# Two-layer gated trunk with attention, memory attention and spatial gating

A Trainium2 kernel in Tile, and a series of changes to it. Each change is traced through the code, then its result is given.

Each of the two layers normalises 1024 tokens, projects them with a seven-product block multiplication, runs three branches and adds their projected sum back to the residual. Every fp32 operand is split into a high and a low part, and `mm3` issues three matmuls per term into PSUM banks, while the scalar engine, the vector engine and GpSimd make the splits and the elementwise work. `in_proj` walks `seq` step by step, prepares weight operands `AHEAD` steps early, and advances at most two side generators (`tables`, `qkv`, `spatial_consts`, `spatial`) after each step. SBUF tiles come from tagged pools such as `s8`, `wt`, `raw` and `b2`, and intermediate results pass between phases through tiles of the `dram` pool. Tracked reads and writes of tiles order the engines and DMAs, and issue-order tokens keep the matmuls and the weight casts in code order.

## The inputs

The reference program's inputs, by name, type and shape:

~~~text
x: float32 [1, 1024, 1024]
mem: float32 [1, 256, 1024]
norm_g: float32 [2, 1024]
w_in: float32 [2, 1024, 6912]
q_norm_g: float32 [2, 64]
k_norm_g: float32 [2, 64]
sg_ln_g: float32 [2, 512]
sg_ln_b: float32 [2, 512]
w_s: float32 [2, 4, 128, 128]
b_s: float32 [2, 4, 128]
mem_norm_g: float32 [2, 1024]
w_mem_kv: float32 [2, 1024, 1024]
w_br: float32 [2, 3, 512, 1024]
w_out: float32 [2, 1024, 1024]
final_g: float32 [1024]
~~~

## The kernel

This version passes the check below. Parts that the changes do not touch are left out, as marked.

~~~python
from contextlib import ExitStack
import concourse.bass as bass
import concourse.tile as tile
from concourse import mybir
from concourse.masks import make_identity
from concourse._compat import with_exitstack
F32 = mybir.dt.float32
F32R = mybir.dt.float32r
AF = mybir.ActivationFunctionType
ALU = mybir.AluOpType
AX = mybir.AxisListType
PSUM = bass.MemoryType.PSUM
P = 128
T = 1024
D = 1024
NT = T // P
KT = D // P
DEPTH = 2
EPS = 1e-6
GRID_W = 64
MEM = 256
NB = 3
IN_W = 6912
Q0, K0, V0, ZA0, UB0, VB0, ZB0, QM0, ZM0, G0 = 0, 512, 640, 768, 1280, 1792, 2304, 2816, 3328, 3840
MOVING = {1: "b11", 2: "b21", 3: "b22", 4: "t4", 5: "t1", 6: "t2", 7: "t3"}
PLACE = {1: -1, 6: 1, 2: 2, 7: 4, 5: 5, 4: 7, 3: 10}
EARLY = 4
AHEAD = 7
LEAD = 3
@with_exitstack
def trunk(ctx, tc, x_in, mem, norm_g, w_in, q_norm_g, k_norm_g, sg_ln_g, sg_ln_b, w_s, b_s,
          mem_norm_g, w_mem_kv, w_br, w_out, final_g, rope_t, out):
    nc = tc.nc
    const = ctx.enter_context(tc.tile_pool(name="const", bufs=1))
    slp = ctx.enter_context(tc.tile_pool(name="slp", bufs=15))
    wp = ctx.enter_context(tc.tile_pool(name="wp", bufs=8))
    rawp = ctx.enter_context(tc.tile_pool(name="rawp", bufs=2))
    b2p = ctx.enter_context(tc.tile_pool(name="b2p", bufs=18))
    sm = ctx.enter_context(tc.tile_pool(name="sm", bufs=4))
    dram = ctx.enter_context(tc.tile_pool(name="dram", bufs=1, space=bass.MemoryType.DRAM))
    ps_t = ctx.enter_context(tc.tile_pool(name="ps_t", bufs=2, space=PSUM))
    ps_m = ctx.enter_context(tc.tile_pool(name="ps_m", bufs=1, space=PSUM))
    def slab(shape=(P, 4, 512), dt=F32R):
        return slp.tile(list(shape), dt, name="s8", tag="s8")
    def wt(shape=(P, 4, 256), dt=F32R):
        return wp.tile(list(shape), dt, name="wt", tag="wt")
    def b2(dt=F32, shape=(P, 512)):
        return b2p.tile(list(shape), dt, name="b2", tag="b2")
    wide = [None]
    def psS(dt=F32):
        return wide[0].tile([P, 1024], dt, name="psS", tag="psS")
    def psB(dt=F32):
        return wide[0].tile([P, 512], dt, name="psB", tag="psB")
    scope = [ctx.enter_context(ExitStack())]
    def banks(n):
        scope[0].close()
        wide[0] = scope[0].enter_context(tc.tile_pool(name="ps%d" % n, bufs=n, space=PSUM, reuse_waits="tile"))
    def psT(dt=F32):
        return ps_t.tile([P, 512], dt, name="psT", tag="psT")
    def psM(dt=F32):
        return ps_m.tile([P, 512], dt, name="psM", tag="psM")
    def psA(dt=F32):
        return ps_m.tile([P, 512], dt, name="psA", tag="psA")
    def f32(ap):
        return ap.bitcast(F32)
    def pe(op):
        tc.stamp_issue_order_token(op.ins, "pe")
    def dma(out, in_):
        nc.sync.dma_start(out=out, in_=in_)
    def put_out(out, in_):
        nc.scalar.dma_start(out=out, in_=in_)
    eye = b2()[:, :P]
    make_identity(nc, eye)
    identr = const.tile([P, P], F32R, name="identr")
    nc.vector.tensor_copy(identr, eye)
    ident = f32(identr)
    mhalf = const.tile([P, 8], F32, name="mhalf")
    nc.vector.memset(mhalf, -0.5)
    def dt_(name, shape):
        return dram.tile(list(shape), F32, name=name)
    x_mid = dt_("x_mid", (T, D))
    def mm3(ps, sh, sl, mh, ml, start, stop, skip=False):
        pe(nc.tensor.matmul(ps, sh, mh, start=start, stop=False, skip_group_check=skip))
        pe(nc.tensor.matmul(ps, sh, ml, start=False, stop=False, skip_group_check=skip))
        pe(nc.tensor.matmul(ps, sl, mh, start=False, stop=stop, skip_group_check=skip))
    def turn(out, in_, idn=None):
        pe(nc.tensor.transpose(out, in_, ident if idn is None else idn))
    def split(h, l, src, scale=None, lo=None):
        lo = lo or nc.vector
        if scale is None:
            nc.scalar.copy(h, src)
            lo.tensor_tensor(out=l, in0=src, in1=f32(h), op=ALU.subtract)
        else:
            nc.scalar.activation(h, src, AF.Copy, scale=scale)
            return nc.vector.scalar_tensor_tensor(out=l, in0=src, scalar=scale, in1=f32(h),
                                                  op0=ALU.mult, op1=ALU.subtract)
    def rstd_of(ss, n, width):
        r = sm.tile([P, n], F32, name="rstd", tag="rstd%d" % n)
        with tc.high_priority(offset=300):
            nc.gpsimd.tensor_scalar(out=r, in0=ss, scalar1=1.0 / width, scalar2=EPS, op0=ALU.mult, op1=ALU.add)
            nc.gpsimd.tensor_tensor(out=r, in0=r, in1=mhalf[:, :n], op=ALU.pow)
        return r
    def rms_rows(x, gb, out=None):
        dump = wt((P, D), F32)
        ss = sm.tile([P, 1], F32, name="ss", tag="ss1")
        nc.scalar.activation(dump, x, AF.Square, accum_out=ss)
        r = rstd_of(ss, 1, D)
        nc.vector.scalar_tensor_tensor(out=x if out is None else out, in0=x, scalar=r, in1=gb, op0=ALU.mult, op1=ALU.mult)
    def fetch(src, c0, ncol, nk=KT, k0=0):
        raw = rawp.tile([P, nk, ncol], F32, name="raw", tag="raw")
        dma(raw, src[k0 * P:(k0 + nk) * P, c0:c0 + ncol].rearrange("(k p) n -> p k n", p=P))
        return raw
    def split_w(raw, lo=None):
        w = wt([P, 2] + [int(n) for n in raw.shape[1:]])
        tc.stamp_issue_order_token(nc.scalar.copy(w[:, 0], raw).ins, "cast")
        (lo or nc.gpsimd).tensor_tensor(out=w[:, 1], in0=raw, in1=f32(w[:, 0]), op=ALU.subtract)
        return w[:, 0], w[:, 1]
    kv_d = [dt_("kv_d%d" % l, (4, P, 4, MEM)) for l in range(DEPTH)]
    raw_kv = []
    wanted = [(l, n) for l in range(DEPTH) for n in range(4)]
    def get_kv():
        if wanted:
            l, n = wanted.pop(0)
            raw_kv.append(fetch(w_mem_kv[l], n * 256, 256))
    def memory(l):
        gb = wt((P, D), F32)
        rows = slab((P, 2, D), F32)
        dma(rows[:, 0], mem[0, :P])
        dma(gb, mem_norm_g[l].partition_broadcast(P))
        dma(rows[:, 1], mem[0, P:2 * P])
        yield
        for mt in range(2):
            rms_rows(rows[:, mt], gb)
        mTh, mTl = slab((P, KT, MEM)), slab((P, KT, MEM))
        for mt in range(2):
            for i in range(2):
                pt = psT() if mt == 0 else (psM, psA)[i]()
                for j in range(4):
                    turn(pt[:, j * P:(j + 1) * P], rows[:, mt, (4 * i + j) * P:(4 * i + j + 1) * P])
                m = slice(mt * P, (mt + 1) * P)
                k = slice(4 * i, 4 * i + 4)
                with tc.high_priority(offset=200):
                    split(mTh[:, k, m], mTl[:, k, m], pt.rearrange("p (k t) -> p k t", k=4))
        yield
        for n in range(4):
            raw = raw_kv.pop(0)
            get_kv()
            W = [split_w(raw[:, i:i + 2], nc.vector if i % 4 else nc.gpsimd) for i in range(0, KT, 2)]
            for j in range(2):
                ps = psB()[:, :256]
                c = slice(j * P, (j + 1) * P)
                for kt in range(KT):
                    wh, wl = W[kt // 2]
                    if n < 2:
                        mm3(ps, wh[:, kt % 2, c], wl[:, kt % 2, c], mTh[:, kt], mTl[:, kt], kt == 0, kt == KT - 1)
                    else:
                        mm3(ps, mTh[:, kt, c], mTl[:, kt, c], wh[:, kt % 2], wl[:, kt % 2], kt == 0, kt == KT - 1)
                s = b2(F32R, (P, 2, 256))
                split(s[:, 0], s[:, 1], ps)
                if n < 2:
                    dma(kv_d[l][2 * n + j, :, :2].rearrange("p a m -> p a m"), f32(s))
                else:
                    for h in range(2):
                        dma(kv_d[l][2 * (n - 2) + h, :, 2:, c], f32(s[:, :, h * P:(h + 1) * P]))
            yield
    class Tokens:
        def __init__(self):
            self.ops = {}
            self.later = []
        def get(self, name):
            if name not in self.ops:
                self.ops[name] = slab(), slab()
            return self.ops[name]
        def rest(self):
            return [z[2] for z in sorted(self.later, key=lambda z: (("t3", "t1", "t4").index(z[0]), z[1]))]
        def put(self, y, tt):
            c = slice((tt % 4) * P, (tt % 4 + 1) * P)
            pts = []
            for i in range(2):
                pt = psT()
                for j in range(4):
                    turn(pt[:, j * P:(j + 1) * P], y[:, (4 * i + j) * P:(4 * i + j + 1) * P])
                pts.append(pt.rearrange("p (k t) -> p k t", k=4))
            if tt < 4:
                for i, name in enumerate(("b11", "b21")):
                    h, l = self.get(name)
                    split(h[:, :, c], l[:, :, c], pts[i])
                return
            four = (P, 4, P)
            tensor = nc.vector.tensor_tensor
            with tc.high_priority(offset=200):
                b12 = b2(F32, four)
                nc.scalar.copy(b12, pts[0])
                h, l = self.get("b22")
                split(h[:, :, c], l[:, :, c], pts[1])
                t1, t2, t3, t4 = (b2(F32, four) for _ in range(4))
                b11, b21 = (tuple(f32(z)[:, :, c] for z in self.get(n)) for n in ("b11", "b21"))
                tensor(out=t3, in0=pts[1], in1=b12, op=ALU.subtract)
                tensor(out=t1, in0=b12, in1=b11[0], op=ALU.subtract)
                tensor(out=t1, in0=t1, in1=b11[1], op=ALU.subtract)
                tensor(out=t2, in0=pts[1], in1=t1, op=ALU.subtract)
                h, l = self.get("t2")
                split(h[:, :, c], l[:, :, c], t2, lo=nc.vector)
            tensor(out=t4, in0=b21[0], in1=t2, op=ALU.subtract)
            tensor(out=t4, in0=t4, in1=b21[1], op=ALU.add)
            def part(name, t):
                def step():
                    h, l = self.get(name)
                    split(h[:, :, c], l[:, :, c], t, lo=nc.gpsimd if name == "t4" else nc.vector)
                self.later.append((name, tt, step))
            for name, t in (("t3", t3), ("t1", t1), ("t4", t4)):
                part(name, t)
    def combos(quad):
        a11, a12, a21, a22 = (quad(j, k) for j in range(2) for k in range(2))
        tensor = nc.vector.tensor_tensor
        def part():
            return b2(F32, (P, 4, P))
        def rest():
            s1, s2 = part(), part()
            tensor(out=s1, in0=a21, in1=a22, op=ALU.add)
            tensor(out=s2, in0=s1, in1=a11, op=ALU.subtract)
            yield 6, split_w(s2)
            s3 = part()
            tensor(out=s3, in0=a11, in1=a21, op=ALU.subtract)
            yield 7, split_w(s3)
            s4 = part()
            tensor(out=s4, in0=a12, in1=s2, op=ALU.subtract)
            yield 5, split_w(s1)
            yield 4, split_w(a22)
            yield 3, split_w(s4)
        return a11, a12, rest()
    zbank = [0]
    class Block:
        def __init__(self, use):
            self.use = use
        def product(self, p, w, h):
            def mm(ps, start):
                for k in range(4):
                    mm3(ps, w[0][:, k], w[1][:, k], h[0][:, k], h[1][:, k], start and k == 0, k == 3, skip=True)
            def add(ps, t, o):
                with tc.high_priority(offset=400):
                    nc.vector.tensor_tensor(out=o, in0=ps, in1=t, op=ALU.add)
            if p == 1:
                self.X = psB()
                mm(self.X, True)
                self.c1 = b2()
                with tc.high_priority(offset=400):
                    nc.scalar.copy(self.c1, self.X)
            elif p == 6:
                self.Y = psB()
# ... lines 251 to 270 left out
            else:
                mm(self.Z, False)
                add(self.Z, self.u2, self.u2)
                self.use(0, 1, self.u2, False)
    def half(th):
        return slice(th * 512, (th + 1) * 512)
    class Layer:
        def __init__(self, l):
            def d(name, *shape):
                return dt_(f"{name}{l}", shape)
# ... lines 281 to 288 left out
            self.k = d("k_d", 2, P, 2, T)
            self.v = d("v_d", P, 2, NT, P)
            self.qs = d("qs_d", 2, NT, P, 512)
    def blocks(L):
        def silu2(z):
            t = b2()
            nc.scalar.activation(t, z, AF.Tanh, scale=0.5)
            nc.vector.scalar_tensor_tensor(out=t, in0=t, scalar=1.0, in1=z, op0=ALU.add, op1=ALU.mult)
            return t
        def keep(dst):
            def use(j, th, z, bank):
                if bank:
                    t = b2()
                    nc.scalar.copy(t, z)
                    z = t
                dma(dst[j][:, half(th)], z)
            return use
        def gate(dst):
            def use(j, th, z, bank):
                dma(dst[j][:, half(th)], silu2(z))
            return use
        def both(dst):
            got = {}
            def use(j, th, z, bank):
                got[j, th] = z
                if (0, th) in got and (1, th) in got:
                    a = silu2(got[1, th])
                    u = got[0, th]
                    (nc.gpsimd if th else nc.vector).tensor_tensor(out=a, in0=a, in1=u, op=ALU.mult)
                    dma(dst[:, half(th)], a)
            return use
        def parts(dst):
            def use(j, th, z, bank):
                h, lo = b2(F32R), b2(F32R)
                split(h, lo, z, lo=nc.vector if bank else nc.gpsimd)
                dma(dst[j][:, 0, half(th)], f32(h))
                dma(dst[j][:, 1, half(th)], f32(lo))
            return use
        def logit(dst):
            def use(j, th, z, bank):
                t = b2() if bank else z
                nc.scalar.activation(t, z, AF.Tanh, scale=0.5)
                put_out(dst[j][:, half(th)], t)
            return use
        out = [(K0, V0, keep(L.proj[4:6]))]
        out += [(Q0 + i * 256, Q0 + i * 256 + P, keep(L.proj[2 * i:2 * i + 2])) for i in range(2)]
        out += [(UB0 + f * P, ZB0 + f * P, both(L.uz[f])) for f in range(4)]
        out += [(VB0 + i * 256, VB0 + i * 256 + P, keep(L.proj[6 + 2 * i:8 + 2 * i])) for i in range(2)]
        out += [(ZA0 + i * 256, ZA0 + i * 256 + P, gate(L.za[2 * i:2 * i + 2])) for i in range(2)]
        out += [(QM0 + i * 256, QM0 + i * 256 + P, parts(L.qm[2 * i:2 * i + 2])) for i in range(2)]
        out += [(ZM0 + i * 256, ZM0 + i * 256 + P, gate(L.zm[2 * i:2 * i + 2])) for i in range(2)]
        out += [(G0 + i * 256, G0 + i * 256 + P, logit(L.g[2 * i:2 * i + 2])) for i in range(12)]
        return out
    def in_proj(L, H, between, side, closing):
        todo = blocks(L)
        n = len(todo)
        seq = [(b + j, p) for b in range(0, EARLY, 2) for p in (1, 2) for j in range(2)]
        seq += [(b + j, p) for b in range(0, EARLY, 2) for p in (6, 7, 5, 4, 3) for j in range(2)]
        seq += sorted(((b, p) for b in range(EARLY, n) for p in PLACE), key=lambda z: 7 * z[0] + PLACE[z[1]])
        state = [Block(use) for _, _, use in todo]
        src = w_in[L.l]
        loads = [(todo[b][0], todo[b + 1][0]) for b in range(0, EARLY, 2)] + [z[:2] for z in todo]
        raws, rests, ops = [], {}, {}
        def get_raw():
            if loads:
                cols = loads.pop(0)
                raw = rawp.tile([P, KT, 2, P], F32, name="raw", tag="raw")
                if cols[1] == cols[0] + P:
                    dma(raw.rearrange("p k j n -> p k (j n)"), src[:, cols[0]:cols[0] + 2 * P].rearrange("(k p) n -> p k n", p=P))
                else:
                    for j, c in enumerate(cols):
                        dma(raw[:, :, j], src[:, c:c + P].rearrange("(k p) n -> p k n", p=P))
                raws.append(raw)
        def quad(raw):
            return lambda j, k: raw[:, 4 * k:4 * k + 4, j]
        def operand(b, p):
            if b < EARLY and p < 3:
                o = split_w(quad(raws[0])(b % 2, p - 1), nc.vector)
                if b % 2 and p == 2:
                    raws.pop(0)
                    get_raw()
                return o
            if b not in rests:
                rests[b] = combos(quad(raws.pop(0)))
            if p < 3:
                return split_w(rests[b][p - 1])
            q, o = next(rests[b][2])
            assert q == p
            if p == 4:
                get_raw()
            return o
        get_raw()
        get_raw()
        made = 0
        running = []
        for i, (b, p) in enumerate(seq):
            while made < min(i + 1 + AHEAD, len(seq)):
                ops[seq[made]] = operand(*seq[made])
                made += 1
            state[b].product(p, ops.pop((b, p)), H.get(MOVING[p]))
            between(i)
            while side and side[0][0] <= i:
                running.append([i, side.pop(0)[1]])
            if i == len(seq) - 8:
                closing()
            for r in [r for r in running if r[0] <= i][:2]:
                m = next(r[1], None)
                if m is None:
                    running.remove(r)
                else:
                    r[0] = i + m
        assert not running and not side
    class Rope:
        def __init__(self, v, tab, nh, tt, out, sq):
            self.v, self.nh, self.out, self.sq = v, nh, out, sq
            self.cos, self.sin = tab[:, 0, tt], tab[:, 1, tt]
        def heads(self, t):
            return t.rearrange("p (h d) -> p h d", h=self.nh)
        def begin(self):
            nc.scalar.activation(self.sq, self.v, AF.Square)
            nc.vector.tensor_tensor(out=self.heads(self.out), in0=self.heads(self.v),
                                    in1=self.cos.unsqueeze(1).broadcast_to([P, self.nh, 64]), op=ALU.mult)
        def turn(self):
            nh = self.nh
            ss = sm.tile([P, nh], F32, name="ssq", tag="ssq%d" % nh)
            nc.vector.tensor_reduce(out=ss, in_=self.heads(self.sq), axis=AX.X, op=ALU.add)
            self.r = rstd_of(ss, nh, 64)
            v5 = self.v.rearrange("p (h a s f) -> p h a s f", h=nh, a=2, s=2)
            o5 = self.sq.rearrange("p (h a s f) -> p h a s f", h=nh, a=2, s=2)
            s5 = self.sin.rearrange("p (a s f) -> p a s f", a=2, s=2)
            for s in range(2):
                nc.vector.tensor_tensor(out=o5[:, :, :, s], in0=v5[:, :, :, 1 - s],
                                        in1=s5[:, :, s].unsqueeze(1).broadcast_to([P, nh, 2, 16]), op=ALU.mult)
            nc.vector.tensor_tensor(out=self.out, in0=self.out, in1=self.sq, op=ALU.add)
        def end(self):
            t3 = self.heads(self.out)
            nc.vector.tensor_tensor(out=t3, in0=t3, in1=self.r.unsqueeze(2).broadcast_to([P, self.nh, 64]), op=ALU.mult)
            return t3
    def rope_table(tab, gb, cs, scale):
        nc.vector.scalar_tensor_tensor(out=tab[:, 0], in0=cs[:, 0], scalar=scale, in1=gb.unsqueeze(1).broadcast_to([P, NT, 64]),
                                       op0=ALU.mult, op1=ALU.mult)
        yield 1
        g5 = gb.rearrange("p (a s f) -> p a s f", a=2, s=2)
        c5 = cs[:, 1].rearrange("p t (a s f) -> p t a s f", a=2, s=2)
        o5 = tab[:, 1].rearrange("p t (a s f) -> p t a s f", a=2, s=2)
        for a in range(2):
            for s in range(2):
                nc.vector.scalar_tensor_tensor(out=o5[:, :, a, s], in0=c5[:, :, a, s], scalar=scale,
                                               in1=g5[:, a, 1 - s].unsqueeze(1).broadcast_to([P, NT, 16]), op0=ALU.mult, op1=ALU.mult)
    tabs = [None]
    def tables(l):
        cs = wt((P, 2, NT, 64), F32)
        dma(cs, rope_t)
        t = b2()
        gains = [t[:, i * 64:(i + 1) * 64] for i in range(2)]
        dma(gains[0], k_norm_g[l].partition_broadcast(P))
        dma(gains[1], q_norm_g[l].partition_broadcast(P))
        yield 2
        tab = slab((P, 2, 2, NT, 64), F32)
        tabs[0] = tab[:, 0], tab[:, 1]
        for i, scale in enumerate((1.0, 0.125)):
            yield 1
            yield from rope_table(tab[:, i], gains[i], cs, scale)
    def qkv(L, tt):
        t = slice(tt * P, (tt + 1) * P)
        qt, kt = b2(F32, (P, 4, P)), b2(F32, (P, 2, P))
        dma(qt, L.proj[0:4, :, t].rearrange("f p t -> p f t"))
        dma(kt, L.proj[4:6, :, t].rearrange("f p t -> p f t"))
        yield 4
        pt = psT()
        for f in range(2):
            turn(pt[:, f * P:(f + 1) * P], kt[:, f])
        kr = b2()
        nc.scalar.copy(kr[:, :256], pt[:, :256])
        pt = psT()
        for f in range(4):
            turn(pt[:, f * P:(f + 1) * P], qt[:, f])
        qr = b2()
        nc.scalar.copy(qr, pt)
        yield 1
        v = kr[:, P:2 * P].rearrange("p (g d) -> p g d", g=2)
        vs = b2(F32R, (P, 2, 2, 64))
        nc.scalar.copy(vs[:, :, 0], v)
        tabk, tabq = tabs[0]
        tmp = b2()
# ... lines 474 to 477 left out
        yield 1
        nc.vector.tensor_tensor(out=vs[:, :, 1], in0=v, in1=f32(vs[:, :, 0]), op=ALU.subtract)
        dma(L.v[:, :, tt], f32(vs).rearrange("p g s d -> p g (s d)"))
        q.turn()
# ... lines 482 to 486 left out
        for s in range(2):
            nc.scalar.copy(ks[:, :, 0, s], k)
        qs = [b2(F32R, (P, 4, 2, 64)) for _ in range(2)]
        for g in range(2):
            nc.scalar.copy(qs[g][:, :, 0], q[:, 4 * g:4 * g + 4])
        yield 1
        for s in range(2):
            nc.vector.tensor_tensor(out=ks[:, :, 1, s], in0=k, in1=f32(ks[:, :, 0, s]), op=ALU.subtract)
        for g in range(2):
            nc.vector.tensor_tensor(out=qs[g][:, :, 1], in0=q[:, 4 * g:4 * g + 4], in1=f32(qs[g][:, :, 0]), op=ALU.subtract)
        yield 1
        pt = psT(F32R)
        for g in range(2):
            for i in range(2):
                turn(pt[:, (2 * g + i) * P:(2 * g + i + 1) * P], ks[:, g, i].rearrange("p s d -> p (s d)"), identr)
        o = b2(F32R)
        nc.scalar.copy(o, f32(pt))
        for g in range(2):
            put_out(L.k[g, :, :, t], f32(o[:, g * 256:(g + 1) * 256]).rearrange("p (i t) -> p i t", i=2))
        yield 1
        for g in range(2):
            pt = psT(F32R)
            for h in range(4):
                turn(pt[:, h * P:(h + 1) * P], qs[g][:, h].rearrange("p s d -> p (s d)"), identr)
            o = b2(F32R)
            nc.scalar.copy(o, f32(pt))
            put_out(L.qs[g, tt], f32(o))
            yield 1
    spat = [None]
    def spatial_consts(l):
        c = slab((P, 2048), F32)
        gbb = c[:, :1024].rearrange("p (i n) -> p i n", i=2)
        dma(gbb[:, 0], sg_ln_g[l].partition_broadcast(P))
        dma(gbb[:, 1], sg_ln_b[l].partition_broadcast(P))
        w = b2(F32, (P, 4, P))
        dma(w, w_s[l].rearrange("g p q -> p g q"))
        bs = b2(F32, (P, 4, P))
        dma(bs, b_s[l].partition_broadcast(P))
        yield 2
        pt = psT()
        for g in range(4):
            turn(pt[:, g * P:(g + 1) * P], w[:, g])
        wsT = wt((P, 4, 2, P))
        split(wsT[:, :, 0], wsT[:, :, 1], pt.rearrange("p (g q) -> p g q", g=4))
        spat[0] = gbb, wsT, bs
    def spatial(L, tt):
        t = slice(tt * P, (tt + 1) * P)
        vt, uz = b2(F32, (P, 4, P)), b2(F32, (P, 4, P))
        dma(vt, L.proj[6:10, :, t].rearrange("f p t -> p f t"))
        dma(uz, L.uz[:, :, t].rearrange("f p t -> p f t"))
        yield 6
        gbb, wsT, bs = spat[0]
        v = psT()
        for f in range(4):
            turn(v[:, f * P:(f + 1) * P], vt[:, f])
        st = sm.tile([P, 6], F32, name="st", tag="st")
        nc.vector.bn_stats(st, v)
        mv = sm.tile([P, 2], F32, name="mv", tag="mv")
        nc.vector.bn_aggr(mv, st)
        vn = b2()
        nc.vector.tensor_scalar(out=vn, in0=v, scalar1=mv[:, 0:1], scalar2=None, op0=ALU.subtract)
        r = rstd_of(mv[:, 1:2], 1, 1)
        yield 1
        nc.vector.scalar_tensor_tensor(out=vn, in0=vn, scalar=r, in1=gbb[:, 0], op0=ALU.mult, op1=ALU.mult)
        nc.vector.tensor_tensor(out=vn, in0=vn, in1=gbb[:, 1], op=ALU.add)
        yield 1
        vh, vl = b2(F32R), b2(F32R)
        nc.scalar.copy(vh, vn)
        yield 1
        nc.vector.tensor_tensor(out=vl, in0=vn, in1=f32(vh), op=ALU.subtract)
        yield 1
        m = b2(F32, (P, 4, P))
        for j in range(2):
            mx = psT()
            for g in range(2):
                c = slice((2 * j + g) * P, (2 * j + g + 1) * P)
                o = mx[:, g * 256:(g + 1) * 256]
                pe(nc.tensor.matmul(o, vh[:, c], wsT[:, 2 * j + g], start=True, stop=False))
                pe(nc.tensor.matmul(o[:, :P], vl[:, c], wsT[:, 2 * j + g, 0], start=False, stop=True))
            mx = mx.rearrange("p (g s q) -> p g s q", g=2, s=2)
            mj = m[:, 2 * j:2 * j + 2]
            nc.vector.tensor_tensor(out=mj, in0=mx[:, :, 1], in1=bs[:, 2 * j:2 * j + 2], op=ALU.add)
            nc.vector.tensor_tensor(out=mj, in0=mx[:, :, 0], in1=mj, op=ALU.add)
        nc.vector.tensor_tensor(out=m, in0=m, in1=uz, op=ALU.mult)
        yield 1
        y = b2(F32R, (P, 4, P)), b2(F32R, (P, 4, P))
        nc.scalar.activation(y[0], m, AF.Copy, scale=0.5)
        yield 1
        nc.vector.scalar_tensor_tensor(out=y[1], in0=m, scalar=0.5, in1=f32(y[0]), op0=ALU.mult, op1=ALU.subtract)
        for i in range(2):
            dma(L.yb[:, :, i, t].rearrange("f p t -> p f t"), f32(y[i]))
    def branch(L, n, y, merged, bank=psM, done=lambda d, th: None):
        first = n == 1
        closed = []
        raws = [fetch(w_br[L.l, n], 0, 512, 4)]
        W = {}
        def pieces(d0):
            if d0 < KT and d0 not in W:
                for j in range(2):
                    W[d0 + j] = split_w(raws[d0 // 4][:, :, (d0 % 4 + j) * P:(d0 % 4 + j + 1) * P])
        pieces(0)
        yield
        raws.append(fetch(w_br[L.l, n], 512, 512, 4))
        order = [(d0, th) for d0 in range(0, KT, 2) for th in range(2)]
        if not first:
# ... lines 592 to 620 left out
    def cross(L, after):
        kv = []
        def heads(i):
            s = slab((P, 2, 4, MEM))
            dma(f32(s), kv_d[L.l][2 * i:2 * i + 2].rearrange("h p a m -> p h a m"))
            kv.extend((s[:, 0], s[:, 1]))
# ... lines 627 to 630 left out
        def load(h, th):
            q = b2(F32R), b2(F32R)
            for i in range(2):
                dma(f32(q[i]), L.qm[h][:, i, half(th)])
            return q
        def scores(i, qh, ql):
            h, th = units[i]
            S = psS()
# ... lines 639 to 645 left out
            nm = sm.tile([P, 4], F32, name="nm4", tag="nm4")
# ... lines 647 to 649 left out
            sums = sm.tile([P, 4], F32, name="sums4", tag="sums4")
# ... lines 651 to 657 left out
        def turned(i):
            p = ps.pop(i)
            parts = []
            for mt in range(2):
                pt = psT()
                for j in range(4):
                    turn(pt[:, j * P:(j + 1) * P], p[:, j * MEM + mt * P:j * MEM + (mt + 1) * P])
                parts.append((b2(F32R), b2(F32R)))
                split(*parts[mt], pt)
            return parts
        def values(i, parts):
            h, th = units[i]
            z = b2()
            dma(z, L.zm[h][:, half(th)])
            acc = psA()
            for mt in range(2):
                m = slice(mt * P, (mt + 1) * P)
                mm3(acc, kv[h][:, 2, m], kv[h][:, 3, m], *parts[mt], mt == 0, mt == 1)
            if len(y) == th:
                y.append((slab(), slab()))
            nc.vector.tensor_tensor(out=z, in0=acc, in1=z, op=ALU.mult)
            split(y[th][0][:, h], y[th][1][:, h], z, 0.5)
        def more(n):
            for _ in range(n):
                next(fill, None)
# ... lines 683 to 701 left out
    def attention(L, fill, after):
        kS = []
        V = None
        def keys(g):
            s = slab((P, 2, T))
            dma(f32(s), L.k[g])
            kS.append(s)
        keys(0)
        qSs = {}
        def query(g, tt):
            q = b2(F32R, (P, 4, P))
            dma(f32(q), L.qs[g, tt].rearrange("p (h t) -> p h t", h=4))
            qSs[g, tt] = q
        query(0, 0)
        V = slab((P, 2, NT, P))
# ... lines 717 to 720 left out
        def scores(k, hh):
# ... lines 722 to 724 left out
            S = psS()
# ... lines 726 to 729 left out
            nm = sm.tile([P, 1], F32, name="nm", tag="nm")
# ... lines 731 to 734 left out
            sums = sm.tile([P, 1], F32, name="sums", tag="sums")
# ... lines 736 to 738 left out
        def turned(G):
            k, c = divmod(G, 4)
            pt = psT()
            for j in range(2):
                for h in range(2):
                    kt = 2 * c + j
                    turn(pt[:, (2 * j + h) * P:(2 * j + h + 1) * P], pp[k][:, h, kt * P:(kt + 1) * P])
            chunks[G] = b2(F32R), b2(F32R)
            with tc.high_priority(offset=100):
                split(*chunks[G], pt)
# ... lines 749 to 771 left out
        def finish(f, th):
            s = half(th)
            sz = b2()
            dma(sz, L.za[f][:, s])
            if th not in y:
                y[th] = slab(), slab()
            of = o[f // 2][:, f % 2, s]
            nc.vector.tensor_tensor(out=of, in0=of, in1=sz, op=ALU.mult)
            split(y[th][0][:, f], y[th][1][:, f], of, 0.5)
# ... lines 781 to 810 left out
    def out_proj(L, mT, x_src, half_done, done, after, resident):
        xt = {}
        def load(c):
            W = []
            for k0 in (0, 4):
                raw = fetch(w_out[L.l], c * 512, 512, 4, k0)
                W += [split_w(raw[:, i], nc.vector if i % 2 else nc.gpsimd) for i in range(4)]
            return W
        def rows(i):
            return slice(2 * i * P, (2 * i + 2) * P)
        def pair(i, cs=slice(0, D)):
            xt[i] = slab((P, 2, D), F32)
            dma(xt[i][:, :, cs], x_src[rows(i), cs].rearrange("(i p) d -> p i d", p=P))
        def products(op, tt, W, kts):
            t = slice((tt % 4) * P, (tt % 4 + 1) * P)
            for kt in kts:
                h, l = mT[tt // 4][kt // 4]
                wh, wl = W[kt]
                mm3(op, h[:, kt % 4, t], l[:, kt % 4, t], wh, wl, kt == 0, kt == KT - 1)
        def add(op, x):
            nc.vector.tensor_tensor(out=x, in0=op, in1=x, op=ALU.add)
        W = load(0)
        for th in range(2):
# ... lines 834 to 837 left out
            for i in range(4):
                tt = 4 * th + i
                if resident:
                    xs.append(xt[tt // 2][:, tt % 2, :512])
                else:
                    xs.append(b2())
                    dma(xs[i], x_src[tt * P:(tt + 1) * P, :512])
            ops = [psM(), psA(), psB(), psB()] if th else [psB() for _ in range(4)]
            steps = [(kt, i) for kt in range(KT) for i in range(4)]
            if th:
# ... lines 848 to 856 left out
        W = load(1)
        for tt in range(NT):
            if not resident and tt % 2 == 0:
                pair(tt // 2, slice(512, D))
# ... lines 861 to 868 left out
    H = Tokens()
    gb = wt((P, D), F32)
    x0 = {}
    def take_x(i):
        s = slab((P, 2, D), F32)
        dma(s, x_in[0, 2 * i * P:(2 * i + 2) * P].rearrange("(i p) d -> p i d", p=P))
        x0[2 * i], x0[2 * i + 1] = s[:, 0], s[:, 1]
    def norm_x(tt):
        rms_rows(x0[tt], gb)
    def second_half(H, put):
        done = []
        def between(i):
            if i in (1, 4):
                put(NT - 2 + i // 4)
            for step in [z for z in H.rest() if z not in done][:2 if i > 2 else 0]:
                done.append(step)
                step()
        return between
    def put_x(tt):
        H.put(x0.pop(tt), tt)
    mems = [memory(0), memory(1)]
    next(mems[0])
    get_kv()
# ... lines 892 to 916 left out
    norm_x(6)
    next(mems[1])
    put_x(4)
    norm_x(7)
    next(mems[1])
    put_x(5)
    between = second_half(H, put_x)
    for l in range(DEPTH):
        L = Layer(l)
        side = [(19, tables(l))]
        side += [(27 + 9 * tt, qkv(L, tt)) for tt in range(NT)]
        side += [(95, spatial_consts(l))]
        side += [(101 + 9 * tt, spatial(L, tt)) for tt in range(NT)]
        xatt = cross(L, lambda y: start_m(y))
        in_proj(L, H, between, side, lambda: next(xatt))
        merged = []
        banks(2)
        yb = []
        for th in range(2):
            s = slab(), slab()
            for i in range(2):
                dma(f32(s[i]), L.yb[:, :, i, half(th)].rearrange("f p t -> p f t"))
            yb.append(s)
        later = []
        def start(*g):
            later.extend(g)
            for x in g:
                next(x)
        b_fill = branch(L, 1, yb, merged)
        next(b_fill)
        def start_m(y):
            m = branch(L, 2, y, merged)
            start(m, attention(L, m, lambda y: start(branch(L, 0, y, merged, psB, turned))))
        mT = [[None, None], [None, None]]
        def turned(d, th):
            if mT[th][d // 4] is None:
                mT[th][d // 4] = slab(), slab()
            h, l = mT[th][d // 4]
            tc.stamp_issue_order_token(split(h[:, d % 4], l[:, d % 4], merged[d // 2][:, d % 2, half(th)], 0.5).ins, "merge")
        xatt.send(b_fill)
        for _ in later.pop():
# ... lines 958 to 962 left out
        def square(x, name, bufs=None):
            ss = sm.tile([P, 1], F32, name=name, tag=name, bufs=bufs or 4)
            nc.scalar.activation(b2(), x, AF.Square, accum_out=ss)
            return ss
        def first_half(tt, x):
            ss = square(x, "ssp", NT)
            nc.gpsimd.tensor_scalar(out=ss, in0=ss, scalar1=1.0 / D, scalar2=EPS, op0=ALU.mult, op1=ALU.add)
            part.append(ss)
        def rstd(tt, x):
            r = sm.tile([P, 1], F32, name="rstd", tag="rstd1")
            ss = square(x[:, 512:], "ss1")
            with tc.high_priority(offset=300):
                nc.gpsimd.tensor_scalar(out=r, in0=ss, scalar1=1.0 / D, scalar2=part[tt], op0=ALU.mult, op1=ALU.add)
                nc.gpsimd.tensor_tensor(out=r, in0=r, in1=mhalf[:, :1], op=ALU.pow)
            return r
        gb = slab((P, D), F32)
        if l + 1 < DEPTH:
            dma(gb, norm_g[l + 1].partition_broadcast(P))
            H = Tokens()
            rows = {}
            def done(tt, x):
                dma(x_mid[tt * P:(tt + 1) * P, 512:], x[:, 512:])
                r = rstd(tt, x)
                nc.vector.scalar_tensor_tensor(out=x, in0=x, scalar=r, in1=gb, op0=ALU.mult, op1=ALU.mult)
                rows[tt] = x
            def after(tt):
                if tt > 1:
                    H.put(rows.pop(tt - 2), tt - 2)
# ... lines 991 to 994 left out
            def half_done(tt, x):
                first_half(tt, x)
                nc.gpsimd.tensor_tensor(out=x, in0=x, in1=gb[:, :512], op=ALU.mult)
            def done(tt, x):
                r = rstd(tt, x)
                nc.scalar.activation(x[:, :512], x[:, :512], AF.Copy, scale=r)
                nc.vector.scalar_tensor_tensor(out=x[:, 512:], in0=x[:, 512:], scalar=r, in1=gb[:, 512:], op0=ALU.mult, op1=ALU.mult)
                for c in range(2):
                    cs = slice(c * 512, (c + 1) * 512)
                    dma(out[0, tt * P:(tt + 1) * P, cs], x[:, cs])
            out_proj(L, mT, x_mid, half_done, done, lambda tt: None, True)
FINISH = {110: (0, 0), 112: (1, 0), 115: (0, 1), 118: (1, 1), 121: (2, 0), 124: (3, 0)}
FINISH_LAST = ((2, 1), (3, 1))
_INS = ['x', 'mem', 'norm_g', 'w_in', 'q_norm_g', 'k_norm_g', 'sg_ln_g', 'sg_ln_b', 'w_s', 'b_s',
        'mem_norm_g', 'w_mem_kv', 'w_br', 'w_out', 'final_g']
def _rope_tables():
    import numpy as np
    t = np.arange(T)
    inv = (np.float32(10000.0) ** (-np.arange(16, dtype=np.float32) / np.float32(16))).astype(np.float32)
    ang = np.stack([(t // GRID_W).astype(np.float32)[:, None] * inv, (t % GRID_W).astype(np.float32)[:, None] * inv], 1)
    c, s = np.cos(ang), np.sin(ang)
    cos = np.stack([c, c], 2).reshape(T, 64).astype(np.float32)
    sin = np.stack([-s, s], 2).reshape(T, 64).astype(np.float32)
    return np.ascontiguousarray(np.stack([cos, sin]).reshape(2, NT, P, 64).transpose(2, 0, 1, 3))
def kernel(**inputs):
# ... lines 1020 to 1028 left out
    for name, a in given.items():
        arrays[f"in_{name}_dram"] = a
        args.append(nc.dram_tensor(f"in_{name}_dram", a.shape, _mybir.dt.from_np(a.dtype), kind="ExternalInput").ap())
    args.append(nc.dram_tensor("out_0_dram", (1, T, D), F32, kind="ExternalOutput").ap())
# ... lines 1033 to 1037 left out
~~~

## The check

Each version is built for the chip and then run in the instruction-level simulator with its race detector on. The run must end, and the outputs must be finite and agree with the reference within bounds. A version can fail by a data race (a PSUM bank conflict among them), a semaphore race, a deadlock, NaN or inf, wrong values, a read of memory that it has not written, or a refusal by the build. The simulator fills memory that was never written with NaN and refuses most reads of bytes that still belong to an earlier tile. Tile gives a tile its slot at its first write; tiles of one tag take their slots in the order in which the code first writes them, while other ready work may be reordered; a deadlock over slots is found when the kernel is built.

## Change 1, to the kernel above

This one passes the check and is taken as given; some later changes start from it.

~~~diff
--- before.py
+++ after.py
@@ -502,7 +502,7 @@
         o = b2(F32R)
         nc.scalar.copy(o, f32(pt))
         for g in range(2):
-            put_out(L.k[g, :, :, t], f32(o[:, g * 256:(g + 1) * 256]).rearrange("p (i t) -> p i t", i=2))
+            dma(L.k[g, :, :, t], f32(o[:, g * 256:(g + 1) * 256]).rearrange("p (i t) -> p i t", i=2))
         yield 1
         for g in range(2):
             pt = psT(F32R)
@@ -510,8 +510,7 @@
                 turn(pt[:, h * P:(h + 1) * P], qs[g][:, h].rearrange("p s d -> p (s d)"), identr)
             o = b2(F32R)
             nc.scalar.copy(o, f32(pt))
-            put_out(L.qs[g, tt], f32(o))
-            yield 1
+            dma(L.qs[g, tt], f32(o))
     spat = [None]
     def spatial_consts(l):
         c = slab((P, 2048), F32)
~~~

## Change 2, to the kernel above

~~~diff
--- before.py
+++ after.py
@@ -328,7 +328,7 @@
             def use(j, th, z, bank):
                 t = b2() if bank else z
                 nc.scalar.activation(t, z, AF.Tanh, scale=0.5)
-                put_out(dst[j][:, half(th)], t)
+                dma(dst[j][:, half(th)], t)
             return use
         out = [(K0, V0, keep(L.proj[4:6]))]
         out += [(Q0 + i * 256, Q0 + i * 256 + P, keep(L.proj[2 * i:2 * i + 2])) for i in range(2)]
@@ -363,7 +363,7 @@
             return lambda j, k: raw[:, 4 * k:4 * k + 4, j]
         def operand(b, p):
             if b < EARLY and p < 3:
-                o = split_w(quad(raws[0])(b % 2, p - 1), nc.vector)
+                o = split_w(quad(raws[0])(b % 2, p - 1), nc.vector if p == 2 else nc.gpsimd)
                 if b % 2 and p == 2:
                     raws.pop(0)
                     get_raw()
~~~

The change issues the stores in `logit` from the sync queue and moves the `p == 1` residual subtraction of the early blocks from the vector engine to GpSimd. Two things are to be checked: whether every GpSimd read of a `raw` tile ends before `get_raw` refills its slot, and whether `t` in `logit` keeps its `b2` slot until its store has read it.

Each early pair shares one `raw` tile, and `seq` takes its operands as (b, 1), (b + 1, 1), (b, 2), (b + 1, 2). Each calls `split_w` once, which is one `nc.scalar.copy` and one subtraction. The tile has eight readers: four copies on the scalar engine, two subtractions on GpSimd for `p == 1`, and two on the vector engine for `p == 2`. `raws.pop(0)` and `get_raw()` follow the fourth call. `raw` has two slots, and the load is the new tile's first write, so a slot passes on only after all eight readers have released the old tile. The moved subtraction touches only `raw` and `w`, both in SBUF.

In `logit`, `t` is a new `b2` tile if `z` is a bank, and `z` itself otherwise. `nc.scalar.activation` writes it and the next line's `dma` reads it. The store waits for the activation by a tracked dependency, and the slot is released only when the store completes. A bank is never the store's source, as the Trainium skill ("PSUM — Partial Sum Buffer") requires, since DMA cannot reach PSUM.

Verdict: it passes the check.

Result: the version passed the check.

## Change 3, on top of change 1

~~~diff
--- before.py
+++ after.py
@@ -24,7 +24,7 @@
 Q0, K0, V0, ZA0, UB0, VB0, ZB0, QM0, ZM0, G0 = 0, 512, 640, 768, 1280, 1792, 2304, 2816, 3328, 3840
 MOVING = {1: "b11", 2: "b21", 3: "b22", 4: "t4", 5: "t1", 6: "t2", 7: "t3"}
 PLACE = {1: -1, 6: 1, 2: 2, 7: 4, 5: 5, 4: 7, 3: 10}
-EARLY = 4
+EARLY = 6
 AHEAD = 7
 LEAD = 3
 @with_exitstack
@@ -67,8 +67,6 @@
         tc.stamp_issue_order_token(op.ins, "pe")
     def dma(out, in_):
         nc.sync.dma_start(out=out, in_=in_)
-    def put_out(out, in_):
-        nc.scalar.dma_start(out=out, in_=in_)
     eye = b2()[:, :P]
     make_identity(nc, eye)
     identr = const.tile([P, P], F32R, name="identr")
@@ -134,13 +132,12 @@
         mTh, mTl = slab((P, KT, MEM)), slab((P, KT, MEM))
         for mt in range(2):
             for i in range(2):
-                pt = psT() if mt == 0 else (psM, psA)[i]()
+                pt = psT()
                 for j in range(4):
                     turn(pt[:, j * P:(j + 1) * P], rows[:, mt, (4 * i + j) * P:(4 * i + j + 1) * P])
                 m = slice(mt * P, (mt + 1) * P)
                 k = slice(4 * i, 4 * i + 4)
-                with tc.high_priority(offset=200):
-                    split(mTh[:, k, m], mTl[:, k, m], pt.rearrange("p (k t) -> p k t", k=4))
+                split(mTh[:, k, m], mTl[:, k, m], pt.rearrange("p (k t) -> p k t", k=4))
         yield
         for n in range(4):
             raw = raw_kv.pop(0)
@@ -188,19 +185,18 @@
                 return
             four = (P, 4, P)
             tensor = nc.vector.tensor_tensor
-            with tc.high_priority(offset=200):
-                b12 = b2(F32, four)
-                nc.scalar.copy(b12, pts[0])
-                h, l = self.get("b22")
-                split(h[:, :, c], l[:, :, c], pts[1])
-                t1, t2, t3, t4 = (b2(F32, four) for _ in range(4))
-                b11, b21 = (tuple(f32(z)[:, :, c] for z in self.get(n)) for n in ("b11", "b21"))
-                tensor(out=t3, in0=pts[1], in1=b12, op=ALU.subtract)
-                tensor(out=t1, in0=b12, in1=b11[0], op=ALU.subtract)
-                tensor(out=t1, in0=t1, in1=b11[1], op=ALU.subtract)
-                tensor(out=t2, in0=pts[1], in1=t1, op=ALU.subtract)
-                h, l = self.get("t2")
-                split(h[:, :, c], l[:, :, c], t2, lo=nc.vector)
+            b12 = b2(F32, four)
+            nc.scalar.copy(b12, pts[0])
+            h, l = self.get("b22")
+            split(h[:, :, c], l[:, :, c], pts[1])
+            t1, t2, t3, t4 = (b2(F32, four) for _ in range(4))
+            b11, b21 = (tuple(f32(z)[:, :, c] for z in self.get(n)) for n in ("b11", "b21"))
+            tensor(out=t3, in0=pts[1], in1=b12, op=ALU.subtract)
+            tensor(out=t1, in0=b12, in1=b11[0], op=ALU.subtract)
+            tensor(out=t1, in0=t1, in1=b11[1], op=ALU.subtract)
+            tensor(out=t2, in0=pts[1], in1=t1, op=ALU.subtract)
+            h, l = self.get("t2")
+            split(h[:, :, c], l[:, :, c], t2, lo=nc.vector)
             tensor(out=t4, in0=b21[0], in1=t2, op=ALU.subtract)
             tensor(out=t4, in0=t4, in1=b21[1], op=ALU.add)
             def part(name, t):
@@ -328,7 +324,7 @@
             def use(j, th, z, bank):
                 t = b2() if bank else z
                 nc.scalar.activation(t, z, AF.Tanh, scale=0.5)
-                put_out(dst[j][:, half(th)], t)
+                dma(dst[j][:, half(th)], t)
             return use
         out = [(K0, V0, keep(L.proj[4:6]))]
         out += [(Q0 + i * 256, Q0 + i * 256 + P, keep(L.proj[2 * i:2 * i + 2])) for i in range(2)]
@@ -363,7 +359,7 @@
             return lambda j, k: raw[:, 4 * k:4 * k + 4, j]
         def operand(b, p):
             if b < EARLY and p < 3:
-                o = split_w(quad(raws[0])(b % 2, p - 1), nc.vector)
+                o = split_w(quad(raws[0])(b % 2, p - 1), nc.vector if p == 2 else nc.gpsimd)
                 if b % 2 and p == 2:
                     raws.pop(0)
                     get_raw()
@@ -427,7 +423,6 @@
     def rope_table(tab, gb, cs, scale):
         nc.vector.scalar_tensor_tensor(out=tab[:, 0], in0=cs[:, 0], scalar=scale, in1=gb.unsqueeze(1).broadcast_to([P, NT, 64]),
                                        op0=ALU.mult, op1=ALU.mult)
-        yield 1
         g5 = gb.rearrange("p (a s f) -> p a s f", a=2, s=2)
         c5 = cs[:, 1].rearrange("p t (a s f) -> p t a s f", a=2, s=2)
         o5 = tab[:, 1].rearrange("p t (a s f) -> p t a s f", a=2, s=2)
@@ -445,10 +440,9 @@
         dma(gains[1], q_norm_g[l].partition_broadcast(P))
         yield 2
         tab = slab((P, 2, 2, NT, 64), F32)
+        rope_table(tab[:, 0], gains[0], cs, 1.0)
+        rope_table(tab[:, 1], gains[1], cs, 0.125)
         tabs[0] = tab[:, 0], tab[:, 1]
-        for i, scale in enumerate((1.0, 0.125)):
-            yield 1
-            yield from rope_table(tab[:, i], gains[i], cs, scale)
     def qkv(L, tt):
         t = slice(tt * P, (tt + 1) * P)
         qt, kt = b2(F32, (P, 4, P)), b2(F32, (P, 2, P))
~~~

The change raises `EARLY` to 6, makes `rope_table` a plain call, drops priority blocks, moves stores to the sync queue, and reassigns some `memory` banks and `operand` subtractions. Two things are to be checked: whether `b2` has slots enough for six early blocks' `c1` beside the tiles of `Tokens.put`, and whether all of `L.proj` that `qkv(L, 0)` loads is stored earlier in code order.

`Tokens.put` at step 4 adds five `b2` tiles to seven pending parts, and `c1` of blocks 0 to 2 makes 15. By step 13 the parts are done, and six `c1` with eight `combos` tiles and the `u2` of blocks 0 and 1 make 16. Eighteen slots cover both.

Products 1 and 2 fill steps 0 to 11, so block 2's product 4 is step 28. Quadrant (1, 0) needs it and becomes `L.proj[3]`, `half(0)`. `qkv(L, 0)` loads `L.proj[0:4, :, t]` at step 27, before that store. This unwritten read needs a run; the build stops first.

Blocks 3, 4 and 5 are `both` blocks. `got[j, th] = z` keeps quadrant (0, 0), the sum in `self.X`, as a bank until quadrant (1, 0), whose product 4 is step 29, 38 or 39. PSUM has eight banks; `psT` takes two and `psM` and `psA` one each, so `psB` has at most four slots, and these tiles hold three. Step 12 takes the fourth as block 0's `self.Y`, kept for its products from step 14 on. Step 13 needs block 1's `self.Y = psB()`. The `pe` token keeps matmuls in order, so every product that frees a bank waits behind step 13, which waits for a bank.

Verdict: it deadlocks.

Result: the version deadlocked.

~~~text
DeadlockException: Deadlock detected!
Tile psB_1334 (needed by I-1335, InstMatmult from kernel.py::81) is waiting for a slot of tag 'psB' (without tag= or offset=, a tile's tag is its name) of pool 'ps4' (bufs=4); all of that tag's slots are held by psB_1162, psB_1237, psB_1261, psB_1316.
Tile wt_1349 (needed by I-1350, InstTensorCopy from kernel.py::113) is waiting for a slot of tag 'wt' (without tag= or offset=, a tile's tag is its name) of pool 'wp' (bufs=8); all of that tag's slots are held by wt_1187, wt_1211, wt_1234, wt_1258, wt_1278, wt_1293, wt_1310, wt_1331.
Tile raw_1494 (needed by I-1495, InstDMACopy from kernel.py::69) is waiting for a slot of tag 'raw' (without tag= or offset=, a tile's tag is its name) of pool 'rawp' (bufs=2); all of that tag's slots are held by raw_1296, raw_1313.
[cut]
~~~

## Change 4, on top of change 1

~~~diff
--- before.py
+++ after.py
@@ -24,7 +24,7 @@
 Q0, K0, V0, ZA0, UB0, VB0, ZB0, QM0, ZM0, G0 = 0, 512, 640, 768, 1280, 1792, 2304, 2816, 3328, 3840
 MOVING = {1: "b11", 2: "b21", 3: "b22", 4: "t4", 5: "t1", 6: "t2", 7: "t3"}
 PLACE = {1: -1, 6: 1, 2: 2, 7: 4, 5: 5, 4: 7, 3: 10}
-EARLY = 4
+EARLY = 6
 AHEAD = 7
 LEAD = 3
 @with_exitstack
@@ -67,8 +67,6 @@
         tc.stamp_issue_order_token(op.ins, "pe")
     def dma(out, in_):
         nc.sync.dma_start(out=out, in_=in_)
-    def put_out(out, in_):
-        nc.scalar.dma_start(out=out, in_=in_)
     eye = b2()[:, :P]
     make_identity(nc, eye)
     identr = const.tile([P, P], F32R, name="identr")
@@ -134,13 +132,12 @@
         mTh, mTl = slab((P, KT, MEM)), slab((P, KT, MEM))
         for mt in range(2):
             for i in range(2):
-                pt = psT() if mt == 0 else (psM, psA)[i]()
+                pt = psT()
                 for j in range(4):
                     turn(pt[:, j * P:(j + 1) * P], rows[:, mt, (4 * i + j) * P:(4 * i + j + 1) * P])
                 m = slice(mt * P, (mt + 1) * P)
                 k = slice(4 * i, 4 * i + 4)
-                with tc.high_priority(offset=200):
-                    split(mTh[:, k, m], mTl[:, k, m], pt.rearrange("p (k t) -> p k t", k=4))
+                split(mTh[:, k, m], mTl[:, k, m], pt.rearrange("p (k t) -> p k t", k=4))
         yield
         for n in range(4):
             raw = raw_kv.pop(0)
@@ -177,7 +174,7 @@
             c = slice((tt % 4) * P, (tt % 4 + 1) * P)
             pts = []
             for i in range(2):
-                pt = psT()
+                pt = (psM, psA)[i]() if tt % 2 else psT()
                 for j in range(4):
                     turn(pt[:, j * P:(j + 1) * P], y[:, (4 * i + j) * P:(4 * i + j + 1) * P])
                 pts.append(pt.rearrange("p (k t) -> p k t", k=4))
@@ -188,19 +185,18 @@
                 return
             four = (P, 4, P)
             tensor = nc.vector.tensor_tensor
-            with tc.high_priority(offset=200):
-                b12 = b2(F32, four)
-                nc.scalar.copy(b12, pts[0])
-                h, l = self.get("b22")
-                split(h[:, :, c], l[:, :, c], pts[1])
-                t1, t2, t3, t4 = (b2(F32, four) for _ in range(4))
-                b11, b21 = (tuple(f32(z)[:, :, c] for z in self.get(n)) for n in ("b11", "b21"))
-                tensor(out=t3, in0=pts[1], in1=b12, op=ALU.subtract)
-                tensor(out=t1, in0=b12, in1=b11[0], op=ALU.subtract)
-                tensor(out=t1, in0=t1, in1=b11[1], op=ALU.subtract)
-                tensor(out=t2, in0=pts[1], in1=t1, op=ALU.subtract)
-                h, l = self.get("t2")
-                split(h[:, :, c], l[:, :, c], t2, lo=nc.vector)
+            b12 = b2(F32, four)
+            nc.scalar.copy(b12, pts[0])
+            h, l = self.get("b22")
+            split(h[:, :, c], l[:, :, c], pts[1])
+            t1, t2, t3, t4 = (b2(F32, four) for _ in range(4))
+            b11, b21 = (tuple(f32(z)[:, :, c] for z in self.get(n)) for n in ("b11", "b21"))
+            tensor(out=t3, in0=pts[1], in1=b12, op=ALU.subtract)
+            tensor(out=t1, in0=b12, in1=b11[0], op=ALU.subtract)
+            tensor(out=t1, in0=t1, in1=b11[1], op=ALU.subtract)
+            tensor(out=t2, in0=pts[1], in1=t1, op=ALU.subtract)
+            h, l = self.get("t2")
+            split(h[:, :, c], l[:, :, c], t2, lo=nc.vector)
             tensor(out=t4, in0=b21[0], in1=t2, op=ALU.subtract)
             tensor(out=t4, in0=t4, in1=b21[1], op=ALU.add)
             def part(name, t):
@@ -328,7 +324,7 @@
             def use(j, th, z, bank):
                 t = b2() if bank else z
                 nc.scalar.activation(t, z, AF.Tanh, scale=0.5)
-                put_out(dst[j][:, half(th)], t)
+                dma(dst[j][:, half(th)], t)
             return use
         out = [(K0, V0, keep(L.proj[4:6]))]
         out += [(Q0 + i * 256, Q0 + i * 256 + P, keep(L.proj[2 * i:2 * i + 2])) for i in range(2)]
@@ -533,7 +529,7 @@
         vt, uz = b2(F32, (P, 4, P)), b2(F32, (P, 4, P))
         dma(vt, L.proj[6:10, :, t].rearrange("f p t -> p f t"))
         dma(uz, L.uz[:, :, t].rearrange("f p t -> p f t"))
-        yield 6
+        yield 4
         gbb, wsT, bs = spat[0]
         v = psT()
         for f in range(4):
@@ -877,8 +873,8 @@
     def second_half(H, put):
         done = []
         def between(i):
-            if i in (1, 4):
-                put(NT - 2 + i // 4)
+            if i in (0, 2):
+                put(NT - 2 + i // 2)
             for step in [z for z in H.rest() if z not in done][:2 if i > 2 else 0]:
                 done.append(step)
                 step()
@@ -922,10 +918,10 @@
     between = second_half(H, put_x)
     for l in range(DEPTH):
         L = Layer(l)
-        side = [(19, tables(l))]
+        side = [(4, tables(l))]
         side += [(27 + 9 * tt, qkv(L, tt)) for tt in range(NT)]
         side += [(95, spatial_consts(l))]
-        side += [(101 + 9 * tt, spatial(L, tt)) for tt in range(NT)]
+        side += [(103 + 9 * tt, spatial(L, tt)) for tt in range(NT)]
         xatt = cross(L, lambda y: start_m(y))
         in_proj(L, H, between, side, lambda: next(xatt))
         merged = []
~~~

The change raises `EARLY` to 6, gives odd `Tokens.put` calls the `psM` and `psA` banks, drops priority blocks, moves stores to the sync queue and retimes side work. Two things are to be checked: whether all of `L.proj` that `qkv(L, 0)` loads at step 27 is stored earlier in code order, and whether `psM` and `psA` are free of `out_proj` accumulators when `put` writes them.

The twelve entries of products 1 and 2 put (2, 6) at step 22 and (2, 4) at step 28. Block 2's quadrant (1, 0) contains `a22` times `t4`, product 4, and `keep` stores it as `L.proj[3]`, `half(0)`. `qkv(L, 0)` loads `L.proj[0:4, :, t]` at step 27, ahead of that store. This is a second fault, met only in a run, and the build does not finish.

`psM` and `psA` have one slot each, and each call makes a new tile. A first write in `put` waits for the accumulator's readers, so no sum is overwritten.

`psB` has at most four slots, since `psT`, `psM` and `psA` take four of the eight banks. `keep` copies the banks of blocks 0 to 2 out, but blocks 3, 4 and 5 use `both`, where `got[j, th] = z` holds `self.X` until product 4 of the same block: steps 29, 38 and 39. Block 0's `self.Y` takes the fourth slot at step 12 and serves its products from step 14. Block 1's `self.Y` at step 13 has no slot. Matmuls issue in `pe` order, so steps 14, 29, 38 and 39 wait for step 13, and step 13 waits for them.

Verdict: it deadlocks.

Result: the version deadlocked.

~~~text
DeadlockException: Deadlock detected!
Tile s8_3609 (needed by I-3610, InstDMACopy from kernel.py::69) is waiting for a slot of tag 's8' (without tag= or offset=, a tile's tag is its name) of pool 'slp' (bufs=15); all of that tag's slots are held by s8_1125, s8_1126, s8_1182, s8_1183, s8_1214, s8_1232, s8_1233, s8_321, s8_322, s8_325, s8_326, s8_837, s8_838, s8_849, s8_850.
Tile psB_1350 (needed by I-1351, InstMatmult from kernel.py::81) is waiting for a slot of tag 'psB' (without tag= or offset=, a tile's tag is its name) of pool 'ps4' (bufs=4); all of that tag's slots are held by psB_1167, psB_1244, psB_1272, psB_1332.
[cut]
~~~

## Change 5, on top of change 1

~~~diff
--- before.py
+++ after.py
@@ -24,7 +24,7 @@
 Q0, K0, V0, ZA0, UB0, VB0, ZB0, QM0, ZM0, G0 = 0, 512, 640, 768, 1280, 1792, 2304, 2816, 3328, 3840
 MOVING = {1: "b11", 2: "b21", 3: "b22", 4: "t4", 5: "t1", 6: "t2", 7: "t3"}
 PLACE = {1: -1, 6: 1, 2: 2, 7: 4, 5: 5, 4: 7, 3: 10}
-EARLY = 4
+EARLY = 6
 AHEAD = 7
 LEAD = 3
 @with_exitstack
@@ -67,8 +67,6 @@
         tc.stamp_issue_order_token(op.ins, "pe")
     def dma(out, in_):
         nc.sync.dma_start(out=out, in_=in_)
-    def put_out(out, in_):
-        nc.scalar.dma_start(out=out, in_=in_)
     eye = b2()[:, :P]
     make_identity(nc, eye)
     identr = const.tile([P, P], F32R, name="identr")
@@ -134,13 +132,12 @@
         mTh, mTl = slab((P, KT, MEM)), slab((P, KT, MEM))
         for mt in range(2):
             for i in range(2):
-                pt = psT() if mt == 0 else (psM, psA)[i]()
+                pt = psT()
                 for j in range(4):
                     turn(pt[:, j * P:(j + 1) * P], rows[:, mt, (4 * i + j) * P:(4 * i + j + 1) * P])
                 m = slice(mt * P, (mt + 1) * P)
                 k = slice(4 * i, 4 * i + 4)
-                with tc.high_priority(offset=200):
-                    split(mTh[:, k, m], mTl[:, k, m], pt.rearrange("p (k t) -> p k t", k=4))
+                split(mTh[:, k, m], mTl[:, k, m], pt.rearrange("p (k t) -> p k t", k=4))
         yield
         for n in range(4):
             raw = raw_kv.pop(0)
@@ -188,19 +185,18 @@
                 return
             four = (P, 4, P)
             tensor = nc.vector.tensor_tensor
-            with tc.high_priority(offset=200):
-                b12 = b2(F32, four)
-                nc.scalar.copy(b12, pts[0])
-                h, l = self.get("b22")
-                split(h[:, :, c], l[:, :, c], pts[1])
-                t1, t2, t3, t4 = (b2(F32, four) for _ in range(4))
-                b11, b21 = (tuple(f32(z)[:, :, c] for z in self.get(n)) for n in ("b11", "b21"))
-                tensor(out=t3, in0=pts[1], in1=b12, op=ALU.subtract)
-                tensor(out=t1, in0=b12, in1=b11[0], op=ALU.subtract)
-                tensor(out=t1, in0=t1, in1=b11[1], op=ALU.subtract)
-                tensor(out=t2, in0=pts[1], in1=t1, op=ALU.subtract)
-                h, l = self.get("t2")
-                split(h[:, :, c], l[:, :, c], t2, lo=nc.vector)
+            b12 = b2(F32, four)
+            nc.scalar.copy(b12, pts[0])
+            h, l = self.get("b22")
+            split(h[:, :, c], l[:, :, c], pts[1])
+            t1, t2, t3, t4 = (b2(F32, four) for _ in range(4))
+            b11, b21 = (tuple(f32(z)[:, :, c] for z in self.get(n)) for n in ("b11", "b21"))
+            tensor(out=t3, in0=pts[1], in1=b12, op=ALU.subtract)
+            tensor(out=t1, in0=b12, in1=b11[0], op=ALU.subtract)
+            tensor(out=t1, in0=t1, in1=b11[1], op=ALU.subtract)
+            tensor(out=t2, in0=pts[1], in1=t1, op=ALU.subtract)
+            h, l = self.get("t2")
+            split(h[:, :, c], l[:, :, c], t2, lo=nc.vector)
             tensor(out=t4, in0=b21[0], in1=t2, op=ALU.subtract)
             tensor(out=t4, in0=t4, in1=b21[1], op=ALU.add)
             def part(name, t):
@@ -328,7 +324,7 @@
             def use(j, th, z, bank):
                 t = b2() if bank else z
                 nc.scalar.activation(t, z, AF.Tanh, scale=0.5)
-                put_out(dst[j][:, half(th)], t)
+                dma(dst[j][:, half(th)], t)
             return use
         out = [(K0, V0, keep(L.proj[4:6]))]
         out += [(Q0 + i * 256, Q0 + i * 256 + P, keep(L.proj[2 * i:2 * i + 2])) for i in range(2)]
@@ -363,7 +359,7 @@
             return lambda j, k: raw[:, 4 * k:4 * k + 4, j]
         def operand(b, p):
             if b < EARLY and p < 3:
-                o = split_w(quad(raws[0])(b % 2, p - 1), nc.vector)
+                o = split_w(quad(raws[0])(b % 2, p - 1), nc.vector if p == 2 else nc.gpsimd)
                 if b % 2 and p == 2:
                     raws.pop(0)
                     get_raw()
@@ -427,7 +423,6 @@
     def rope_table(tab, gb, cs, scale):
         nc.vector.scalar_tensor_tensor(out=tab[:, 0], in0=cs[:, 0], scalar=scale, in1=gb.unsqueeze(1).broadcast_to([P, NT, 64]),
                                        op0=ALU.mult, op1=ALU.mult)
-        yield 1
         g5 = gb.rearrange("p (a s f) -> p a s f", a=2, s=2)
         c5 = cs[:, 1].rearrange("p t (a s f) -> p t a s f", a=2, s=2)
         o5 = tab[:, 1].rearrange("p t (a s f) -> p t a s f", a=2, s=2)
@@ -445,10 +440,9 @@
         dma(gains[1], q_norm_g[l].partition_broadcast(P))
         yield 2
         tab = slab((P, 2, 2, NT, 64), F32)
+        rope_table(tab[:, 0], gains[0], cs, 1.0)
+        rope_table(tab[:, 1], gains[1], cs, 0.125)
         tabs[0] = tab[:, 0], tab[:, 1]
-        for i, scale in enumerate((1.0, 0.125)):
-            yield 1
-            yield from rope_table(tab[:, i], gains[i], cs, scale)
     def qkv(L, tt):
         t = slice(tt * P, (tt + 1) * P)
         qt, kt = b2(F32, (P, 4, P)), b2(F32, (P, 2, P))
@@ -533,7 +527,7 @@
         vt, uz = b2(F32, (P, 4, P)), b2(F32, (P, 4, P))
         dma(vt, L.proj[6:10, :, t].rearrange("f p t -> p f t"))
         dma(uz, L.uz[:, :, t].rearrange("f p t -> p f t"))
-        yield 6
+        yield 4
         gbb, wsT, bs = spat[0]
         v = psT()
         for f in range(4):
@@ -877,8 +871,8 @@
     def second_half(H, put):
         done = []
         def between(i):
-            if i in (1, 4):
-                put(NT - 2 + i // 4)
+            if i in (0, 2):
+                put(NT - 2 + i // 2)
             for step in [z for z in H.rest() if z not in done][:2 if i > 2 else 0]:
                 done.append(step)
                 step()
@@ -922,10 +916,10 @@
     between = second_half(H, put_x)
     for l in range(DEPTH):
         L = Layer(l)
-        side = [(19, tables(l))]
+        side = [(4, tables(l))]
         side += [(27 + 9 * tt, qkv(L, tt)) for tt in range(NT)]
         side += [(95, spatial_consts(l))]
-        side += [(101 + 9 * tt, spatial(L, tt)) for tt in range(NT)]
+        side += [(103 + 9 * tt, spatial(L, tt)) for tt in range(NT)]
         xatt = cross(L, lambda y: start_m(y))
         in_proj(L, H, between, side, lambda: next(xatt))
         merged = []
~~~

The change raises `EARLY` to 6, starts `tables` at step 4 with plain `rope_table` calls, drops priority blocks, moves stores to the sync queue and retimes side work. Two things are to be checked: whether `tab` and `cs` get `s8` and `wt` slots without a cyclic wait, and whether all of `L.proj` that `qkv(L, 0)` loads is stored earlier in code order.

`cs` is first written after the operand of step 11, so operands 4 to 11 hold the eight `wt` slots; the product of step 4, earlier in the code, frees one. `rope_table` reads `cs` at step 6. Seven operand pairs of `Tokens` and `tab` make fifteen `s8` tiles for fifteen slots. Neither wait is cyclic.

Block 2's product 4 is step 28, after twelve steps of products 1 and 2 and ten of blocks 0 and 1. `L.proj[3]`, `half(0)`, needs it, yet `qkv(L, 0)` loads `L.proj[0:4, :, t]` at step 27. That unwritten read is a second fault, which needs a finished build.

The build ends at `psB`, with at most four slots, since `psT`, `psM` and `psA` take four of the eight banks. For blocks 3, 4 and 5 `both` stores quadrant (0, 0), still in the bank `self.X`, in `got` until quadrant (1, 0) arrives with product 4, at steps 29, 38 and 39. Step 12 gives block 0's `self.Y` the last slot, needed again from step 14. Step 13 writes block 1's `self.Y`, a fifth bank. The `pe` order holds steps 14, 29, 38 and 39 behind step 13, so no bank is released.

Verdict: it deadlocks.

Result: the version deadlocked.

~~~text
DeadlockException: Deadlock detected!
Tile s8_3609 (needed by I-3610, InstDMACopy from kernel.py::69) is waiting for a slot of tag 's8' (without tag= or offset=, a tile's tag is its name) of pool 'slp' (bufs=15); all of that tag's slots are held by s8_1125, s8_1126, s8_1182, s8_1183, s8_1214, s8_1242, s8_1243, s8_321, s8_322, s8_325, s8_326, s8_837, s8_838, s8_849, s8_850.
Tile psB_1350 (needed by I-1351, InstMatmult from kernel.py::81) is waiting for a slot of tag 'psB' (without tag= or offset=, a tile's tag is its name) of pool 'ps4' (bufs=4); all of that tag's slots are held by psB_1167, psB_1253, psB_1277, psB_1332.
[cut]
~~~

## Change 6, on top of change 2

~~~diff
--- before.py
+++ after.py
@@ -363,7 +363,7 @@
             return lambda j, k: raw[:, 4 * k:4 * k + 4, j]
         def operand(b, p):
             if b < EARLY and p < 3:
-                o = split_w(quad(raws[0])(b % 2, p - 1), nc.vector if p == 2 else nc.gpsimd)
+                o = split_w(quad(raws[0])(b % 2, p - 1), nc.vector)
                 if b % 2 and p == 2:
                     raws.pop(0)
                     get_raw()
@@ -534,7 +534,7 @@
         vt, uz = b2(F32, (P, 4, P)), b2(F32, (P, 4, P))
         dma(vt, L.proj[6:10, :, t].rearrange("f p t -> p f t"))
         dma(uz, L.uz[:, :, t].rearrange("f p t -> p f t"))
-        yield 6
+        yield 4
         gbb, wsT, bs = spat[0]
         v = psT()
         for f in range(4):
~~~

The change returns the `p == 1` residual subtraction of the early blocks to the vector engine and shortens the first wait in `spatial` from six steps to four. Two things are to be checked: whether `spat[0]` holds the current layer's constants when `spatial(L, 0)` resumes, and whether the `b2` and `psT` slots of the interleaved `qkv` and `spatial` steps come free in first-write order.

`spatial_consts(l)` starts at step 95, waits `yield 2`, and sets `spat[0]` when it resumes. `spatial(L, 0)` starts at step 101 and reads `gbb, wsT, bs = spat[0]` after `yield 4`, at step 105. Both belong to the same `side` list, so the layer is the same. The `[:2]` limit serves older entries of `running` first, so a delay cannot put `spatial(L, 0)` ahead. The early subtraction on `nc.vector` still counts as a reader of `raw` before its slot passes on.

Every printed `psT` tile is emptied in the step that fills it: in `qkv` by `nc.scalar.copy`, in `spatial` `v` by `bn_stats` and `tensor_scalar`, and `mx` by two adds. None lives across a yield, so two slots serve any interleaving. A `spatial` call ends ten steps after its start, and the next starts after nine. The widest overlap of two `spatial` calls is `m`, `y[0]`, `y[1]`, `vt` and `uz`; with `bs` that is six of eighteen `b2` slots, against seven with `yield 6` (`uz`, `vh`, `vl` and `m` beside the next call's `vt` and `uz`, and `bs`). Beside the tail of `qkv` a waiting call holds only `vt` and `uz`, and their readers follow in its own steps.

Verdict: it passes the check.

Result: the version passed the check.
